# A change to a kernel

A Trainium2 kernel in Tile. Each change is traced through the code before it is run; then its result is given, and at the end why.

## The inputs

From the reference program:

~~~python
D_MODEL = 1024
BATCH = 1
SEQ = 512
DEPTH = 2
HEAD_DIM = 64
A_HEADS = 6
A_PATTERNS = ((128, 1), (512, 4), (2048, 16))
B_HEADS = 5
B_QK_DIM = 32
B_V_DIM = 64
C_HEADS = 5
C_Q_RANK = 192
C_KV_RANK = 128
C_NOPE_DIM = 64
C_ROPE_DIM = 32
C_V_DIM = 64
C_ROPE_THETA = 10000.0
ROPE_THETA = 500000.0
ROPE_FRACTION = 4
IN_COLS = (A_HEADS * HEAD_DIM, A_HEADS * HEAD_DIM, A_HEADS * HEAD_DIM,
           B_HEADS * 2 * B_QK_DIM, B_HEADS * 2 * B_QK_DIM, B_HEADS * B_V_DIM,
           C_Q_RANK, C_KV_RANK, C_ROPE_DIM)
IN_WIDTH = sum(IN_COLS)
MIX_WIDTH = A_HEADS * HEAD_DIM + B_HEADS * B_V_DIM + C_HEADS * C_V_DIM
N_EXPERTS = 16
CAPACITY_FACTOR = 2
EXPERT_FF = 1408
Q_BLOCK = 128
NORM_EPS = 1e-6
SUBLN_EPS = 1e-5
NEG_INF = -1e30
kernel_name = 'hybrid_dilated_diff_mla_ec_encoder'
_drawn_inputs = setup_inputs
def setup_inputs(seed: int = 0) -> dict:
    key = jax.random.key(seed)
    ks = jax.random.split(key, 24)
    f32 = jnp.float32
    def nrm(k, shape, fan_in):
        return jax.random.normal(k, shape, f32) * (fan_in ** -0.5)
    def gain(k, shape):
        return 1.0 + 0.02 * jax.random.normal(k, shape, f32)
    x = jax.random.normal(ks[0], (BATCH, SEQ, D_MODEL), f32)
    offsets = jax.random.randint(ks[1], (BATCH, 1), 0, 1024)
    positions = (jnp.arange(SEQ, dtype=jnp.int32)[None, :] + offsets).astype(jnp.int32)
    return {
        'x': x,
        'positions': positions,
        'attn_norm_g': gain(ks[2], (DEPTH, D_MODEL)),
        'w_in': nrm(ks[3], (DEPTH, D_MODEL, IN_WIDTH), D_MODEL),
        'lam_q1': 0.1 * jax.random.normal(ks[4], (DEPTH, B_QK_DIM), f32),
        'lam_k1': 0.1 * jax.random.normal(ks[5], (DEPTH, B_QK_DIM), f32),
        'lam_q2': 0.1 * jax.random.normal(ks[6], (DEPTH, B_QK_DIM), f32),
        'lam_k2': 0.1 * jax.random.normal(ks[7], (DEPTH, B_QK_DIM), f32),
        'diff_subln_g': gain(ks[8], (DEPTH, B_V_DIM)),
        'mla_q_norm_g': gain(ks[9], (DEPTH, C_Q_RANK)),
        'mla_w_uq': nrm(ks[10], (DEPTH, C_Q_RANK, C_HEADS * (C_NOPE_DIM + C_ROPE_DIM)), C_Q_RANK),
        'mla_kv_norm_g': gain(ks[11], (DEPTH, C_KV_RANK)),
        'mla_w_ukv': nrm(ks[12], (DEPTH, C_KV_RANK, C_HEADS * (C_NOPE_DIM + C_V_DIM)), C_KV_RANK),
        'dil_out_g': gain(ks[13], (DEPTH, A_HEADS * HEAD_DIM)),
        'mla_out_g': gain(ks[14], (DEPTH, C_HEADS * C_V_DIM)),
        'w_out': nrm(ks[15], (DEPTH, MIX_WIDTH, D_MODEL), MIX_WIDTH),
        'ffn_norm_g': gain(ks[16], (DEPTH, D_MODEL)),
        'w_router': nrm(ks[17], (DEPTH, D_MODEL, N_EXPERTS), D_MODEL),
        'w_gate': nrm(ks[18], (DEPTH, N_EXPERTS, D_MODEL, EXPERT_FF), D_MODEL),
        'w_up': nrm(ks[19], (DEPTH, N_EXPERTS, D_MODEL, EXPERT_FF), D_MODEL),
        'w_down': nrm(ks[20], (DEPTH, N_EXPERTS, EXPERT_FF, D_MODEL), EXPERT_FF),
        'final_norm_g': gain(ks[21], (D_MODEL,)),
    }
def setup_inputs(seed=0):
    import zlib
    import numpy as np
    out = dict(_drawn_inputs(seed))
    spreads = {}
    factors = {'lam_q1': 2.934,
     'lam_q2': 7.34,
     'lam_k2': 3.576,
     'diff_subln_g': 4.299,
     'mla_q_norm_g': 4.434,
     'mla_kv_norm_g': 2.698,
     'dil_out_g': 3.372,
     'mla_out_g': 3.927,
     'ffn_norm_g': 3.528,
     'final_norm_g': 2.776}
    for name, (base, spread) in spreads.items():
        noise = np.random.default_rng([zlib.crc32(name.encode()), seed]).standard_normal(out[name].shape)
        drawn = base * np.exp(spread * noise) if base else spread * noise
        out[name] = __import__('jax').numpy.asarray(drawn.astype(out[name].dtype))
    for name, factor in factors.items():
        out[name] = (out[name] * factor).astype(out[name].dtype)
    return out
~~~

## The kernel

This version passes the check below. Parts that the changes do not touch are left out, as marked.

~~~python
import math
from contextlib import ExitStack
import numpy as np
import concourse.bass as bass
import concourse.tile as tile
from concourse import mybir
from concourse.masks import make_identity
from concourse._compat import with_exitstack
F32 = mybir.dt.float32
F32R = mybir.dt.float32r
BF16 = mybir.dt.bfloat16
I32 = mybir.dt.int32
U32 = mybir.dt.uint32
AF = mybir.ActivationFunctionType
ALU = mybir.AluOpType
AX = mybir.AxisListType
PSUM = bass.MemoryType.PSUM
DRAM = bass.MemoryType.DRAM
P = 128
S = 512
D = 1024
L = 2
NT = S // P
KD = D // P
E = 16
FF = 1408
NJ = FF // P
CAP = 64
SLOT = 3072
RING = 3
SEQ = [0, 1, 4, 's0', 2, 3, 's2', 5, 6, 7, 9, 8, 'hx', 10, 11, 's1']
PAD = 168
AFTER = [[2, 3, 5, 8], [1, 5, 7, 10], [2, 3, 6, 9]]
H_ON = 'vvvvavaa'
L_ON = 'ppvvvvvv'
W_AT = [56, 59, 63, 65, 65, 66, 67, 68]
FILL = {65: 3, 66: 3, 67: 6, 68: 6, 69: 6, 70: 3, 71: 1, 72: 3, 73: 3, 74: 3, 75: 3, 76: 3, 62: 1}
SPLIT_IN = [2, 3, 2, 3] + [0, 2, 3] * 3 + [0] + [2, 3] * 4
LAG = 5
ON_DVE = [4, 9, 36, 45, 54]
OC_ON = 'aaaaaaaa'
HQ_ON = 'aaaap'
WHEN = [[(1, 0), (2, 6), (3, 2), (3, 2), (6, 0), (8, 6), (9, 2)], [(1, 0), (2, 6), (3, 2), (4, 2), (6, 2), (7, 6), (8, 4)]]
EVAC = (0, 1)
EXPS = (1, 3)
MIX = (1, 6)
TURN = 3
VALUES = (2, 6)
PREP = [-3, 8, 8, 0, 6]
PLAN = [(0, 1), (1, 1), (2, 2), (3, 2), (4, 2), (0, 0), (1, 2), (5, 2)]
PART_ON = 'vvav'
# ... lines 52 to 57 stand in the diff
FIRST_MARKS = 0
SCATTER_AT = (2, 4)
HALVED = 8
EASE = 5
RES = {}
DIRECT = (3,)
WARM_0 = ()
WARM_A = (256,)
WARM_C = (512, 512)
WARM_P = (512,)
WARM_B = {4: 512, 6: 256}
BOTH = 'aaaaaaaa2222222323333333'
def order_out():
    work = []
    for k in range(KD):
        work += [(t, k, "a") for t in range(3)] + [(0, k, "b"), (0, k, "c")]
        if k == KD - 2:
            work += [(1, q, part) for q in range(KD - 1) for part in "bc"]
    work += [(1, KD - 1, "b"), (1, KD - 1, "c")]
    ks = {"2": [4, 5, 2, 3, 0, 1, 6, 7], "3": [4, 5, 2, 3, 0, 1, 6, 7], "a": [4, 5, 6, 7, 0, 1, 2, 3]}
    for c in BOTH:
        k = ks[c].pop(0)
        work += [(3, k, "a")] if c == "a" else [(int(c), k, "b"), (int(c), k, "c")]
    n = len(work) - HALVED
    return [(*w, (0, 1)) for w in work[:n]] + [(*w, (h,)) for h in range(2) for w in work[n:]]
XT_ACT = ((3, 0), (3, 1))
GROUPS = ((0, 1), (2,), (3,))
PB = 9
RB = 24
SA = 64 ** -0.5
SB = 32 ** -0.5
SC = 96 ** -0.5
BIG = 1.0e30
TWO_PI = 6.283185
INV_A = [1.0, 0.193922758102417, 0.03760603070259094, 0.00729266507551074, 0.001414213445968926,
         0.00027424818836152554, 5.3182957344688475e-05, 1.0313385246263351e-05]
INV_B = [1.0, 0.03760603070259094, 0.001414213445968926, 5.3182957344688475e-05]
INV_C = [1.0, 0.5623413324356079, 0.3162277638912201, 0.17782793939113617, 0.10000000149011612,
         0.05623412877321243, 0.03162277862429619, 0.017782794311642647, 0.009999999776482582,
         0.005623413249850273, 0.003162277862429619, 0.0017782794311642647, 0.0010000000474974513,
         0.000562341301701963, 0.0003162277862429619, 0.00017782794020604342]
SHUF_A = [i ^ 8 if i < 16 else i for i in range(32)]
SHUF_B = [i ^ 4 if i < 8 else i for i in range(32)]
SHUF_C = [i ^ 16 for i in range(32)]
PG_Q, PG_KV, PG_MIX, PG_LAM, PG_WR, PG_FFN, PG_N = 0, 2, 3, 11, 139, 267, 283
CN_INV, CN_MIXS, CN_MIXE, CN_BS, CN_REST, CN_TOK, CN_N = 0, 1, 17, 81, 86, 89, 93
ORDER = [6, 11, 7, 12, 8, 13, 9, 14, 10, 15, 0, 1, 2, 3, 4, 5]
def twelve_bits(v, n):
    out, rest = [], v
    for _ in range(n):
        m, e = math.frexp(rest)
        piece = math.ldexp(math.floor(m * 4096.0), e - 12)
        out.append(piece)
        rest -= piece
    return out
@with_exitstack
def body(ctx, tc, x_in, pos, w_in, w_uq, w_ukv, w_out, w_gate, w_up, w_down, gatt, gfin, params, consts, band, sel, out):
    nc = tc.nc
    cp = ctx.enter_context(tc.tile_pool(name="cp", bufs=1))
    ring = ctx.enter_context(tc.tile_pool(name="ring", bufs=1, reuse_waits="tile"))
    pp = ctx.enter_context(tc.tile_pool(name="pp", bufs=8, space=PSUM))
    dp = ctx.enter_context(tc.tile_pool(name="dp", bufs=1, space=DRAM))
    uid = [0]
    def nm(s):
        uid[0] += 1
        return f"{s}_{uid[0]}"
    def bank():
        return pp.tile([P, 512], F32, tag="ps", name=nm("ps"))
    state = {"extra": None}
    def slot(tag):
        return ring.tile([P, SLOT], F32, tag=tag, name=nm("slot"))
    def load(src):
        v = state["extra"]()
        tc.keep_in_program_order(nc.sync.dma_start(v, src))
        return v[:, :FF], v[:, FF:]
    cn = cp.tile([P, CN_N], F32, name="cn")
    x = cp.tile([P, NT, D], F32, name="x")
    gcol = cp.tile([P, L, KD], F32, name="gcol")
    nc.sync.dma_start(gcol, gatt)
    mhalf = cp.tile([P, 8], F32, name="mhalf")
    nc.vector.memset(mhalf, -0.5)
    ident = cp.tile([P, P], F32, name="ident")
    make_identity(nc, ident)
# ... lines 141 to 146 left out
    xrow_d = [dp.tile([S, D], F32, name=f"xrow_d{l}") for l in range(L)]
# ... lines 148 to 151 left out
    def row_rstd(pool, ss, n, eps):
        v = pool.tile([P, 8], F32, tag="rr", bufs=RB, name=nm("v"))[:, :1]
        nc.vector.tensor_scalar(v, ss, 1.0 / n, eps, op0=ALU.mult, op1=ALU.add)
        return power(pool, v, 1)
    def make_angles(pool):
        iota_i = pool.tile([P, S], I32, tag="P", bufs=PB, name="iota_i")[:, :P]
# ... lines 158 to 161 left out
        w = [pool.tile([P, S], F32, tag="P", bufs=PB, name=f"tabw{i}").rearrange("p (a b) -> p a b", a=4) for i in range(2)]
        pi, ni = w[0][:, 0].bitcast(I32), w[0][:, 1].bitcast(I32)
# ... lines 164 to 177 left out
        def steps():
            yield tc.keep_in_program_order(V.tensor_copy(ang, pi))
            yield V.tensor_scalar(ang, ang, cn[:, CN_INV : CN_INV + 1], None, op0=ALU.mult)
            yield V.tensor_scalar(ah, ang, 4097.0, None, op0=ALU.mult)
# ... lines 182 to 184 left out
            yield V.tensor_scalar(f, ah, c[0], None, op0=ALU.mult)
            yield from frac(f)
            for part, piece in ((al, c[0]), (ah, c[1])):
                yield V.tensor_scalar(u, part, piece, None, op0=ALU.mult)
                yield from frac(u)
                yield V.tensor_add(f, f, u)
            yield V.tensor_scalar(ah, ah, c[2], None, op0=ALU.mult)
            yield V.scalar_tensor_tensor(ah, al, c[1], ah, op0=ALU.mult, op1=ALU.add)
# ... lines 193 to 196 left out
            yield V.tensor_scalar(f, f, 0.25, None, op0=ALU.add)
            yield from wrap(f)
        def sines():
            got = []
            for src, tag in ((f, "w0"), (u, "w1")):
                wide = pool.tile([P, S], F32, tag=tag, name=f"wide_{tag}")
                nc.gpsimd.memset(wide, 0.0)
                for t in range(NT):
                    q = slice(32 * t, 32 * t + 32)
                    nc.scalar.activation(wide[q, t * P : (t + 1) * P], src[q], AF.Sin, scale=TWO_PI)
# ... lines 207 to 209 left out
    def make_tables(tabs, sl, cs, sn):
        for i in range(6):
# ... lines 212 to 214 left out
            if i % 2 == 0:
                nc.vector.tensor_scalar(tabs[i][q], pt[q], cn[q, CN_REST + i // 2 : CN_REST + i // 2 + 1], None, op0=ALU.add)
# ... lines 217 to 219 left out
    def attention(l, ap, wk, op):
        lam_init = 0.8 - 0.6 * math.exp(-0.3 * l)
        tab_c = ap.tile([P, 2, S], F32, name="tab_c")
        pg = ap.tile([P, PG_N], F32, name="pg")
# ... lines 224 to 234 left out
        for tag, bufs, size in (("P", PB, S), ("st", 4, 4 * S), ("lq", 3, 8), ("lp", 4, 8), ("pad", 1, PAD), *((f"pt{i}", 1, 4 * S) for i in range(4)), ("rr", RB, 8), ("w0", 2, S), ("w1", 2, S), ("w2", 2, S), ("w3", 2, S), ("a", 2, E)):
            for _ in range(bufs):
                wk.tile([P, size], F32, tag=tag, bufs=bufs, name=nm("lay"))
        rb = wk.tile([P, S], F32, tag="P", bufs=PB, name="rb")
# ... lines 239 to 256 left out
        def fetch():
            if len(loaded) < len(plan):
                c0, n, _ = plan[len(loaded)]
                v = slot(f"s{(len(loaded) + 2) % RING}")[:, : KD * n].rearrange("p (k f) -> p k f", k=KD)
                cuts = (0, 128, n) if not loaded else (0, n)
                for a, b in zip(cuts, cuts[1:]):
                    tc.keep_in_program_order(nc.sync.dma_start(v[:, :, a:b], w_in[l, :, c0 + a : c0 + b].rearrange("(k p) f -> p k f", p=P)))
                    if l == 0 and not loaded and a == 0:
                        for t in range(NT):
                            tc.keep_in_program_order(nc.sync.dma_start(x[:, t, :], x_in[t * P : (t + 1) * P, :]))
# ... lines 267 to 271 left out
        nc.sync.dma_start(pg, params[l])
# ... lines 273 to 278 left out
        def split(i):
# ... lines 280 to 285 left out
            for a, m in cols:
                src = loaded[gi][:, ks[0] : ks[-1] + 1, a : a + m]
                nc.scalar.copy(w[:, 0, :, o : o + m], src)
                nc.vector.tensor_tensor(w[:, 1, :, o : o + m], src, w[:, 0, :, o : o + m].bitcast(F32), op=ALU.subtract)
                o += m
            return w, o
        def turn_x(t):
            for h in range(2):
                pt = bank()
                for k in range(4):
                    nc.tensor.transpose(pt[:, k * P : (k + 1) * P], x[:, t, (h * 4 + k) * P : (h * 4 + k + 1) * P], ident)
                gx = wk.tile([P, S], F32, tag="P", bufs=PB, name=nm("gx")).rearrange("p (k s) -> p k s", k=4)
                g = gcol[:, l, h * 4 : h * 4 + 4].unsqueeze(2).to_broadcast([P, 4, P])
                hv = xh[:, h * 4 : h * 4 + 4, t * P : (t + 1) * P]
                nc.vector.tensor_tensor(gx, pt.rearrange("p (k s) -> p k s", k=4), g, op=ALU.mult)
                nc.scalar.copy(hv, gx)
                nc.vector.tensor_tensor(xl[h][:, :, t * P : (t + 1) * P], gx, hv.bitcast(F32), op=ALU.subtract)
        def row_norms():
            ss = wk.tile([P, 8], F32, tag="rr", bufs=RB, name=nm("ss"))[:, :NT]
            for t in range(NT):
                junk = wk.tile([P, D], F32, tag="pt1", bufs=1, name=nm("junk"))
                op_ = nc.scalar.activation(junk, x[:, t, :], AF.Square, accum_out=ss[:, t : t + 1])
                tc.keep_in_program_order(op_)
            v = wk.tile([P, 8], F32, tag="rr", bufs=RB, name=nm("v"))[:, :NT]
            nc.vector.tensor_scalar(v, ss, 1.0 / D, 1e-6, op0=ALU.mult, op1=ALU.add)
            return power(wk, v, NT)
        def spread(r):
            b = bank()
            for t in range(NT):
                nc.tensor.transpose(b[:, t * P : (t + 1) * P], r[:, t : t + 1].to_broadcast([P, P]), ident)
            nc.scalar.copy(rb, b)
        def heat(n):
            if n:
                b = bank()
                for _ in range(n):
                    nc.tensor.matmul(b[:, :P], ident, ident, start=True, stop=True)
# ... lines 322 to 330 left out
        def get_lam():
            for i in range(2):
                a = PG_LAM + 64 * i
                tc.keep_in_program_order(nc.vector.tensor_mul(ljunk, pg[:, a : a + 32], pg[:, a + 32 : a + 64]))
                nc.vector.tensor_reduce(lam4[:, i : i + 1], ljunk, axis=AX.X, op=ALU.add)
# ... lines 336 to 338 left out
            tc.keep_in_program_order(nc.vector.tensor_mul(mixg, pg[:, PG_MIX : PG_MIX + 8], cn[:, CN_MIXS + 8 * l : CN_MIXS + 8 * l + 8]))
        def rope(ps, dst, lo, hi, cos, sin, scale, shuf):
            raw = wk.tile([P, S], F32, tag="w0", name=nm("raw"))
            nc.vector.scalar_tensor_tensor(raw[lo:hi], ps, scale, rb[lo:hi], op0=ALU.mult, op1=ALU.mult)
# ... lines 343 to 345 left out
            nc.gpsimd.tensor_tensor(rc[lo:hi], raw[lo:hi], cos[lo:hi], op=ALU.mult)
            nc.vector.tensor_tensor(sw[lo:hi], sw[lo:hi], sin[lo:hi], op=ALU.mult)
            nc.vector.tensor_tensor(dst, rc[lo:hi], sw[lo:hi], op=ALU.add)
# ... lines 349 to 353 left out
        def post_c(i, m):
            def go(b):
                n = min(m, 64) if i == 1 else m
                sq[i] = wk.tile([P, S], F32, tag="P", bufs=PB, name=nm("sq"))
                cqr[i] = wk.tile([P, S], F32, tag="P", bufs=PB, name=nm("cqr"))
                nc.vector.tensor_tensor(cqr[i][:n], b[:n], rb[:n], op=ALU.mult)
# ... lines 360 to 366 left out
        def c_sums():
            nc.gpsimd.tensor_tensor(sq[0][:64], sq[0][:64], sq[1][:64], op=ALU.add)
            ss = wk.tile([P, 8], F32, tag="rr", bufs=RB, name=nm("ss"))
            v = wk.tile([P, 8], F32, tag="rr", bufs=RB, name=nm("v"))
            for j, i, n in ((0, 0, 192), (4, 2, 128)):
                b = bank()
                for t in range(NT):
                    nc.tensor.transpose(b[:, t * P : (t + 1) * P], sq[i][:, t * P : (t + 1) * P], ident)
                nc.vector.tensor_reduce(ss[:, j : j + 4], b.rearrange("p (t c) -> p t c", t=NT), axis=AX.X, op=ALU.add)
                nc.vector.tensor_scalar(v[:, j : j + 4], ss[:, j : j + 4], 1.0 / n, 1e-6, op0=ALU.mult, op1=ALU.add)
            sq["r"] = power(wk, v, 8)
        def c_scale():
            for i0, i1, parts in ((0, 4, ((0, P, PG_Q), (1, 64, PG_Q + 1))), (4, 8, ((2, P, PG_KV),))):
                b = bank()
                for t in range(NT):
                    nc.tensor.transpose(b[:, t * P : (t + 1) * P], sq["r"][:, i0 + t : i0 + t + 1].to_broadcast([P, P]), ident)
                for i, n, g in parts:
                    nc.vector.scalar_tensor_tensor(cqn[i][:n], cqr[i][:n], pg[:n, g : g + 1], b[:n], op0=ALU.mult, op1=ALU.mult)
        def c_values():
            for t in range(NT):
                pv = bank()
                tc.keep_in_program_order(nc.tensor.matmul(pv[:, :320].rearrange("p (h c) -> p h c", h=5), cqn[2][:, t * P : (t + 1) * P], ukv[:, :, 64:128], start=True, stop=True))
                nc.scalar.copy(vC[:, t, :], pv[:, :320])
        def halves(roped):
            hi = wk.tile([P, S], F32R, tag="P", bufs=PB, name=nm("hi"))
            lo = wk.tile([P, S], F32R, tag="P", bufs=PB, name=nm("lo"))
# ... lines 393 to 415 left out
        def at(step, order, fn):
# ... lines 417 to 438 left out
        def head_C(h):
            qk = []
            def prep(n):
# ... lines 442 to 462 left out
                def turn_q():
                    keep["sw"] = sw = wk.tile([P, S], F32, tag="w1", name=nm("sw"))
                    nc.vector.stream_shuffle(sw[64:96], keep["q"][64:96], SHUF_C)
                    nc.gpsimd.tensor_tensor(keep["q"][64:96], keep["q"][64:96], tab_c[64:96, 0], op=ALU.mult)
                def mul_q():
                    V.tensor_tensor(keep["sw"][64:96], keep["sw"][64:96], tab_c[64:96, 1], op=ALU.mult)
                def add_q():
                    V.tensor_tensor(keep["q"][64:96], keep["q"][64:96], keep["sw"][64:96], op=ALU.add)
# ... lines 471 to 478 left out
                for d, o, fn in plan_:
                    at(n + d, o, fn)
# ... lines 481 to 492 left out
        def least(ps, mn, t):
            if t is None:
                nc.vector.tensor_reduce(mn, ps, axis=AX.X, op=ALU.min)
            else:
                o0 = 384 - t * P
                nc.vector.tensor_tensor_reduce(out=ps, in0=ps, in1=bandt[:, o0 : o0 + S], scale=1.0, scalar=3.0e38, op0=ALU.add, op1=ALU.min, accum_out=mn)
        def expo(ps, mn, lcol):
            e = wk.tile([P, S], F32, tag="P", bufs=PB, name=nm("P"))
            nc.scalar.activation(e, ps, AF.Exp, bias=mn, scale=-1.0, accum_out=lcol)
            return e
        def unit(n, score, masked, lcol, maps, keep):
# ... lines 504 to 519 left out
            def mix():
                nc.vector.reciprocal(ls[1], ls[1])
                nc.vector.scalar_tensor_tensor(ls[1], ls[1], neglam, lcol, op0=ALU.mult, op1=ALU.mult)
                nc.vector.scalar_tensor_tensor(es[0], es[1], ls[1], es[0], op0=ALU.mult, op1=ALU.add)
            at(n, 0, scores)
            at(n, 5, maxima)
            at(n + EXPS[0], EXPS[1], exps)
            if maps == 2:
                at(n + MIX[0], MIX[1], mix)
        units = [(m, i, t) for m in range(8) for t in range(NT) for i in range(2)]
        ent, pairs = {}, {}
        def turn(n):
# ... lines 532 to 534 left out
            for kc in range(NT):
                nc.tensor.transpose(b[:, kc * P : (kc + 1) * P], e[:, kc * P : (kc + 1) * P], ident)
# ... lines 537 to 543 left out
            at(n + LAG + EVAC[0], EVAC[1], evac)
        def values(m, s):
# ... lines 546 to 557 left out
            def back():
                keep["t"] = tk = bank()
                for t in range(NT):
                    nc.tensor.transpose(tk[:, t * P : (t + 1) * P], keep["o"][:, t * P : (t + 1) * P], ident)
# ... lines 562 to 564 left out
            def total():
                ss = wk.tile([P, 8], F32, tag="lp", bufs=4, name=nm("ss"))
                nc.vector.tensor_reduce(ss, keep["q"].rearrange("p (g c) -> p g c", c=64), axis=AX.X, op=ALU.add)
                nc.vector.scalar_tensor_tensor(ss, ss, 1.0 / 64, keep["l"], op0=ALU.mult, op1=ALU.add)
                keep["r"] = r = wk.tile([P, 8], F32, tag="lp", bufs=4, name=nm("r"))
                nc.gpsimd.tensor_tensor(r, ss, mhalf, op=ALU.pow)
            def scale():
                keep["y"] = y = wk.tile([P, S], F32, tag="w0", name=nm("y"))
                nc.vector.tensor_tensor(y.rearrange("p (g c) -> p g c", c=64), keep["t"].rearrange("p (g c) -> p g c", c=64), keep["r"].unsqueeze(2).to_broadcast([P, 8, 64]), op=ALU.mult)
            def forth():
                keep["b"] = b = bank()
                for t in range(NT):
                    nc.tensor.transpose(b[:, t * P : (t + 1) * P], keep["y"][:, t * P : (t + 1) * P], ident)
            def place():
                for i in range(2):
                    b, hi, lo = keep["b"][:, 256 * i : 256 * i + 256], oh[m][i], ol[m][i]
                    nc.scalar.activation(hi, b, AF.Copy, scale=mixg[:, m : m + 1])
                    nc.vector.scalar_tensor_tensor(lo, b, mixg[:, m : m + 1], hi.bitcast(F32), op0=ALU.mult, op1=ALU.subtract)
            for (d, o_), fn in zip(WHEN[m == 7], (copy, back, square, total, scale, forth, place)):
                at(s + d, o_, fn)
        for pos, h in enumerate(ORDER):
            first = 8 * (pos // 2)
            n = PREP[0] if pos == 0 else max(PREP[1], first - PREP[2]) if h < 11 else PREP[3] if pos == 3 else first - PREP[4]
            at(n, -1, lambda pos=pos, n=n: heads[pos][0](n))
# ... lines 589 to 595 left out
        def step(n):
            if 0 <= n < last:
                start(n)
            if 0 <= n - LAG < last:
                at(n, TURN, lambda n=n: turn(n - LAG))
                if units[n - LAG][1:] == (1, NT - 1):
                    at(n + VALUES[0], VALUES[1], lambda n=n: values(units[n - LAG][0], n + VALUES[0]))
# ... lines 603 to 609 left out
        held = []
        for i in range(len(chunks)):
# ... lines 612 to 631 left out
            if i == 2:
# ... lines 633 to 636 left out
                else:
                    for q in range(6):
                        rows = slice(0, P) if q < 4 else slice(64, 96)
                        nc.scalar.dma_start(tabs[q][rows], tab_d[q, rows])
# ... lines 641 to 656 left out
        late = op.tile([P, 16, 256], F32R, tag="big", name="oh")
        raw, wh, wl = {}, {}, {}
        def fetch_out(k0, k1, v, queue=nc.sync):
            for j in range(2):
                h, step_ = ORDER[2 * k0 + j], ORDER[2 * k0 + 2 + j] - ORDER[2 * k0 + j] if k1 > k0 + 1 else 1
                src = w_out[l].rearrange("(h r) d -> r h d", r=64)[:, h : h + (k1 - k0 - 1) * step_ + 1 : step_, :]
                queue.dma_start(v[64 * j : 64 * j + 64], src)
            for k in range(k0, k1):
                raw[k] = v[:, k - k0, :]
        va = slot("s0")[:, : 3 * D].rearrange("p (k f) -> p k f", k=3)
        vb = slot("s1")[:, : 3 * D].rearrange("p (k f) -> p k f", k=3)
# ... lines 668 to 670 left out
        soon = ring.tile([P, 12, 256], F32R, tag="s2", name=nm("oh"))
        oh = [(soon[:, m], late[:, m]) for m in range(KD)]
# ... lines 673 to 675 left out
        def split_w(k):
            if k % 2 == 0:
                lo = wk.tile([P, 2, D], F32R, tag="st", bufs=4, name=nm("wl"))
# ... lines 679 to 681 left out
            if k in (2, 4):
                hi = wk.tile([P, 2, D], F32R, tag=f"pt{k // 2 - 1}", bufs=1, name=nm("wh"))
                wh.update({k + i: cut(hi[:, i]) for i in range(2)})
            if k == 6:
                hi = ring.tile([P, 3, D], F32R, tag="s1", name=nm("wh"))
                wh.update({k + i: cut(hi[:, i]) for i in range(2)})
                ol.extend([(v[:, :256], v[:, 256:]) for v in cut(hi[:, 2])])
            for src, hi, lo in zip(cut(raw[k]), wh[k], cut(wl[k])):
                if H_ON[k] == "a":
                    nc.scalar.copy(hi, src)
                else:
                    nc.vector.tensor_copy(hi, src)
                (nc.gpsimd if L_ON[k] == "p" else nc.vector).tensor_tensor(lo, src, hi.bitcast(F32), op=ALU.subtract)
            if k == 2:
                fetch_out(6, 8, slot("s0")[:, : 2 * D].rearrange("p (k f) -> p k f", k=2), nc.gpsimd)
        for k in range(KD):
            at(W_AT[k], 7, lambda k=k: split_w(k))
        blocks = {}
        def product(t, k, parts="abc", halves=(0, 1)):
# ... lines 701 to 703 left out
            hi, lo = oh[k][t // 2][:, q], ol[k][t // 2][:, q]
# ... lines 705 to 713 left out
        def residual(t, h):
            n = 512 // RES.get((t, h), 1)
            for c in range(0, 512, n):
                xv = x[:, t, h * 512 + c : h * 512 + c + n]
                nc.vector.tensor_tensor(xv, blocks[t][1 + h][:, c : c + n], xv, op=ALU.add)
# ... lines 719 to 727 left out
    for l in range(L):
        with ExitStack() as es:
            ap = es.enter_context(tc.tile_pool(name=f"at{l}", bufs=1, reuse_waits="tile"))
# ... lines 731 to 737 left out
                    spots[tag] = [wk.tile([P, size], F32, tag=tag, **({"bufs": 1} if tag == "pt3" else {}), name=nm(name)), 0, size]
# ... lines 739 to 744 left out
            pg = cp.tile([P, 144], F32, tag="pgf", name=nm("pgf"))
            nc.gpsimd.dma_start(pg, params[l, :, PG_WR : PG_WR + 144])
            gf = pg[:, 128:136]
            wr = pg[:, 0:128].rearrange("p (k e) -> p k e", k=KD)
            tc.keep_in_program_order(nc.vector.tensor_tensor(wr, wr, gf.unsqueeze(2).to_broadcast([P, KD, E]), op=ALU.mult))
# ... lines 750 to 767 left out
            nc.vector.tensor_reduce(fold, ident.rearrange("p (g r e) -> p r e g", g=4, r=2)[:, 0], axis=AX.X, op=ALU.add)
# ... lines 769 to 780 left out
            def stats(t):
                v, r = rr(), rstds[:, t : t + 1]
                nc.vector.tensor_add(v, ss[t][:, 0:1], ss[t][:, 1:2])
                nc.vector.tensor_scalar(v, v, 1.0 / D, 1e-6, op0=ALU.mult, op1=ALU.add)
                nc.gpsimd.tensor_tensor(r, v, mhalf[:, :1], op=ALU.pow)
                rs[t] = r
            def logits(t, h):
# ... lines 788 to 791 left out
                for k in range(4):
                    nc.tensor.transpose(pt[:, k * P : (k + 1) * P], x[:, t, (h * 4 + k) * P : (h * 4 + k + 1) * P], ident)
                copy(xT, pt.rearrange("p (k s) -> p k s", k=4))
                def go():
# ... lines 796 to 802 left out
                    for k in range(4):
                        kk = 4 * h + k
                        nc.tensor.matmul(pl[t][32 * k : 32 * k + 32, E : E + P], pg[:, E * kk : E * kk + 32], xT[:, k, :], start=(h == 0), stop=(h == 1))
# ... lines 806 to 810 left out
            def choose(t):
# ... lines 812 to 818 left out
                nc.vector.tensor_scalar(a, a, asum, None, op0=ALU.mult)
                def go():
                    pa = bank()
                    nc.tensor.transpose(pa[:E, :P], a, ident)
# ... lines 823 to 829 left out
            def warm(widths, part=None):
# ... lines 831 to 833 left out
                if part is not None:
# ... lines 835 to 837 left out
            def best(h):
                for i in range(8):
                    o = (7 - i if h == 1 else i) * 8
                    v8 = vals[h][:, o : o + 8]
                    src, dst = (aff, spare)[i % 2][h], (spare, aff)[i % 2][h]
                    if h == 2 and i == 0:
                        src = last["aff"]
                    nc.vector.max(v8, src)
                    if i < 7:
                        nc.vector.match_replace(dst, v8, src, -1.0)
# ... lines 848 to 852 left out
                go[t, h] = logits(t, h)
            def add_up(t):
                if t < NT - 1:
                    go.pop((t, 0))()
                go.pop((t, 1))()
                go[t] = choose(t)
            def settle(t):
                go.pop(t)()
                if t == GROUPS[0][-1]:
                    best(0)
                if t == GROUPS[1][-1]:
                    best(1)
                    for j in range(8):
                        nc.gpsimd.tensor_copy(va[:, 7 - j : CAP : 8], vals[1][:, j:CAP:8])
            def hook(t):
                return [lambda: turn_x(t, 0)], [lambda: turn_x(t, 1), lambda: stats(t)], [lambda: add_up(t)], [lambda: settle(t)]
            def keep_rows(t):
                nc.gpsimd.dma_start(xrow_d[l][t * P : (t + 1) * P, :], x[:, t, :])
            def squares(t):
                keep_rows(t)
                for h in range(2):
                    square(t, h)
            a0, a1, a2 = hook(0), hook(1), hook(2)
            due = []
            for i, (t, k, part, halves) in enumerate(work):
                while due and due[0][0] <= i:
                    for fn in due.pop(0)[2]:
                        fn()
                product(t, k, part, halves)
                if all(q[0] != t for q in work[i + 1 :]):
                    if t < NT - 1:
                        squares(t)
                        due += [(i + 1 + d, t, fns) for d, fns in zip(AFTER[t], (a0, a1, a2)[t])]
                        due.sort(key=lambda q: q[:2])
                if i == len(work) - HALVED - 1:
                    square(NT - 1, 0)
                    turn_x(NT - 1, 0)
                if i == len(work) - HALVED - 1 + EASE:
                    go.pop((NT - 1, 0))()
            t = NT - 1
            warm(WARM_0)
            keep_rows(t)
            square(t, 1)
            turn_x(t, 1)
            for _, _, fns in due:
                for fn in fns:
                    fn()
            warm(WARM_A)
            stats(t)
            add_up(t)
            settle(t)
            warm(WARM_C)
            best(2)
            low = wide[:E, 3 * P : 3 * P + 1]
            nc.vector.tensor_max(va, vals[2], va)
            nc.vector.tensor_reduce(low, va, axis=AX.X, op=ALU.min)
            b = bank()
            nc.tensor.transpose(b[:, :E], low.to_broadcast([E, P]), ident[:E, :E])
            mask = wide[:, P : 2 * P].bitcast(BF16)[:, :P].rearrange("p (t c e) -> p t c e", t=NT, c=2)
            for c, op in enumerate((ALU.is_gt, ALU.is_equal)):
                nc.vector.tensor_tensor(mask[:, :, c, :], a_all, b[:, :E].unsqueeze(1).to_broadcast([P, NT, E]), op=op)
            b = bank()
            rank = b[:, :P].rearrange("p (t c e) -> p t c e", t=NT, c=2)
            flat = mask.rearrange("p t c e -> p t (c e)")
            nc.tensor.matmul(b[:, :P].rearrange("p (t q) -> p t q", t=NT), tri, flat, start=True, stop=False)
            for t in range(NT - 1):
                n = NT - 1 - t
                nc.tensor.matmul(b[:, P - 32 * n : P].rearrange("p (t q) -> p t q", t=n), every, flat[:, t : t + 1, :].to_broadcast([P, n, 32]), start=False, stop=False)
            for t in range(NT):
                nc.tensor.matmul(rank[:, :, 1, :], every, mask[:, t : t + 1, 0, :].to_broadcast([P, NT, E]), start=False, stop=(t == NT - 1))
            both = wide[:, :P].rearrange("p (t c e) -> p t c e", t=NT, c=2)
            nc.vector.scalar_tensor_tensor(both, rank, 1.0, mask, op0=ALU.add, op1=ALU.mult)
            nc.vector.tensor_tensor(code, both[:, :, 0, :], both[:, :, 1, :], op=ALU.add)
        with tc.tile_pool(name=f"fx{l}", bufs=1, reuse_waits="tile") as fx, tc.tile_pool(name=f"fw{l}", bufs=2, side="right", reuse_waits="tile") as fw:
            hold = {"n": 0}
            def wide():
                return fw.tile([P, 2 * FF], F32, tag="hx", bufs=1, name=nm("hx"))
            def xslot(i):
                return fx.tile([P, 2 * FF], F32, tag=f"x{i}", name=nm("xslot"))
            first_x = {i: xslot(i) for i in sorted(q for q in SEQ if isinstance(q, int))}
# ... lines 933 to 947 stand in the diff
            def chosen(dst, p, t0, t1):
                n = t1 - t0
                return nc.vector.tensor_tensor(
                    dst[:, t0:t1].rearrange("p t (e s) -> p t e s", e=2),
                    iota[:, 1:65].unsqueeze(1).unsqueeze(1).to_broadcast([P, n, 2, CAP]),
                    code[:, t0:t1, 2 * p : 2 * p + 2].unsqueeze(3).to_broadcast([P, n, 2, CAP]),
# ... lines 954 to 960 stand in the diff
                    if t < 2:
                        nc.scalar.activation(at_[:, t], at_[:, t], AF.Copy, scale=rstds[:, t : t + 1])
                    elif t % 2 == 0:
                        q = at_[:, t : t + 2]
                        nc.vector.tensor_tensor(q, q, rstds[:, t : t + 2].unsqueeze(2).to_broadcast([P, 2, P]), op=ALU.mult)
                return at_
            def fill(at_, xe, k0, n, pin=False):
                b = bank()
                for k in range(n):
                    c = (k0 + k) * P
                    for t in range(NT):
                        made = nc.tensor.matmul(b[:, k * P : (k + 1) * P], x[:, t, c : c + P], at_[:, t], start=(t == 0), stop=(t == NT - 1))
                        if pin:
# ... lines 974 to 980 stand in the diff
                for t in range(NT):
                    nc.tensor.matmul(g[:, 0:4], o3[:, t].bitcast(F32), info[:, t, p, :], start=(t == 0), stop=(t == NT - 1))
                for t in range(NT):
# ... lines 984 to 1002 stand in the diff
            def results(p, bs):
                hx = wide()
                yh, yl = hx[:, 0:D].bitcast(F32R), hx[:, D : 2 * D].bitcast(F32R)
                for h in range(2):
                    q = slice(h * 512, h * 512 + 512)
                    nc.scalar.activation(yh[:, q], bs[h], AF.Copy, scale=gates[:, p : p + 1])
                    nc.vector.scalar_tensor_tensor(yl[:, q], bs[h], gates[:, p : p + 1], yh[:, q].bitcast(F32), op0=ALU.mult, op1=ALU.subtract)
                return yh, yl
            def scatter(oh, ys, t0):
                for t in (t0, t0 + 1):
                    for h in range(2):
                        b = bank()
                        for part in ys:
                            tc.keep_in_program_order(nc.tensor.matmul(b, oh[:, t * P : (t + 1) * P], part[:, h * 512 : h * 512 + 512], start=(part is ys[0]), stop=(part is ys[1])))
                        xv = x[:, t, h * 512 : h * 512 + 512]
                        nc.vector.tensor_tensor(xv, b, xv, op=ALU.add)
            def take_x(t, h):
                whole[t, h] = bank()
                nc.tensor.matmul(whole[t, h], ident, x[:, t, h * 512 : h * 512 + 512], start=True, stop=False)
            cuts = ((0, 46), (46, 46), (92, 36))
            pending = None
            xe, xg = gathered(), places(0)
            warm(WARM_P)
            for f in EARLY[0]:
                fill(xg, xe, *f)
            ohs = {}
            for p in range(8):
                acc = []
                for w in (w_gate, w_up):
                    bs = [bank() for _ in cuts]
                    acc.append(bs)
                    for k in range(KD):
                        ws = load(w[l, p, k])
                        for b, (q0, qn) in zip(bs, cuts):
                            for i in range(2):
                                tc.keep_in_program_order(nc.tensor.matmul(b[64 * i : 64 * i + 64, : qn * NJ], xe[:, k, 64 * i : 64 * i + 64], ws[i][:, q0 * NJ : (q0 + qn) * NJ], start=(k == 0), stop=(k == KD - 1)))
                        if w is w_gate and p == 0:
                            for f in EARLY[k + 1] if k + 1 < len(EARLY) else ():
                                fill(xg, xe, *f, pin=True)
                            if k == FIRST_MARKS:
# ... lines 1043 to 1054 stand in the diff
                    hv = hh[:, :, q0 : q0 + qn].rearrange("p j q -> p q j")
                    nc.scalar.activation(hv, g[:, : qn * NJ].rearrange("p (q j) -> p q j", j=NJ), AF.Silu)
                    nc.vector.tensor_tensor(hv, u[:, : qn * NJ].rearrange("p (q j) -> p q j", j=NJ), hv, op=ALU.mult)
                if p < 7:
                    nxt = gathered()
                    for k0 in (0, 4):
                        turn_rows(rows, nxt, k0)
                for j0, n in ((0, 4), (4, 4), (8, 3)):
                    b = bank()
                    for q in range(n):
                        nc.tensor.transpose(b[:, q * P : (q + 1) * P], hh[:, j0 + q, :], ident)
                    nc.vector.tensor_copy(hT[:, j0 : j0 + n, :], b[:, : n * P].rearrange("p (q s) -> p q s", q=n))
                bs = [bank(), bank()]
                ahead = [(t, h) for t in range(NT - 1) for h in range(2)] if p == 7 else []
                whole = {}
                for lo in range(0, NJ * D, FF):
                    hi = lo + FF
                    ws = load(w_down[l, p, lo // FF])
                    e = lo
                    while e < hi:
                        j, h = e // D, e % D // 512
                        z = min(hi, (e // 512 + 1) * 512)
                        for i in range(2):
                            tc.keep_in_program_order(nc.tensor.matmul(bs[h][64 * i : 64 * i + 64, e % 512 : e % 512 + z - e], hT[:, j, 64 * i : 64 * i + 64], ws[i][:, e - lo : z - lo], start=(j == 0), stop=(j == NJ - 1)))
                        e = z
                    if ahead and lo > 0:
                        take_x(*ahead.pop(0))
                ys = results(p, bs)
                if p < 7:
                    pending = ohs.pop(p), ys
                    xe = nxt
            yh, yl = ys
            oh = ohs.pop(7)
            def put(t, h):
                alone = (t, h) not in whole
                if alone:
                    whole[t, h] = bank()
                for part in (yh, yl):
                    nc.tensor.matmul(whole[t, h], oh[:, t * P : (t + 1) * P], part[:, h * 512 : h * 512 + 512], start=(alone and part is yh), stop=(part is yl))
                return alone
            if l < L - 1:
                for t in range(NT):
                    for h in range(2):
                        xv = x[:, t, h * 512 : h * 512 + 512]
                        if put(t, h):
                            nc.vector.tensor_tensor(xv, whole[t, h], xv, op=ALU.add)
                        else:
                            (nc.scalar.copy if END_ON[2 * t + h] == "a" else nc.vector.tensor_copy)(xv, whole[t, h])
            else:
                rows = [slot(f"s{i}") for i in range(RING)]
                gt = rows[0][:, 0:D]
                nc.scalar.dma_start(gt, gfin.to_broadcast([P, D]))
                outs = [rows[1 + t // 2][:, t % 2 * D : (t % 2 + 1) * D] for t in range(NT)]
                rs = cp.tile([P, 4, NT], F32, name="rs")
                def total(t, h):
                    if (t, h) not in whole:
                        take_x(t, h)
                    put(t, h)
                    nc.scalar.activation(outs[t][:, h * 512 : h * 512 + 512], whole[t, h], AF.Square, scale=D ** -0.5, accum_out=rs[:, h, t : t + 1])
                def norm(t):
                    nc.vector.tensor_scalar(rs[:, 2, t : t + 1], rs[:, 0, t : t + 1], rs[:, 1, t : t + 1], 1e-6, op0=ALU.add, op1=ALU.add)
                    nc.gpsimd.tensor_tensor(rs[:, 3, t : t + 1], rs[:, 2, t : t + 1], mhalf[:, :1], op=ALU.pow)
                def scale_out(t):
                    for h in range(2):
                        q = slice(h * 512, h * 512 + 512)
                        nc.vector.scalar_tensor_tensor(outs[t][:, q], whole[t, h], rs[:, 3, t : t + 1], gt[:, q], op0=ALU.mult, op1=ALU.mult)
                        (nc.sync if h == 0 else nc.scalar).dma_start(out[t * P : (t + 1) * P, q], outs[t][:, q])
                for t in range(NT):
                    total(t, 0)
                    total(t, 1)
                    norm(t)
                    if t > 0:
                        scale_out(t - 1)
                scale_out(NT - 1)
            state["extra"] = None
def shape_constants():
    f32 = np.float32
    consts = np.zeros((P, CN_N), f32)
    for g in range(4):
        consts[32 * g : 32 * g + 28, CN_INV] = INV_A + INV_B + INV_C
# ... lines 1135 to 1159 left out
_INS = ["x", "positions", "w_in", "mla_w_uq", "mla_w_ukv", "w_out", "w_gate", "w_up", "w_down", "gatt", "gfin", "params", "consts", "band", "sel"]
def lay_out(inputs):
    a = {k: np.ascontiguousarray(np.asarray(v)) for k, v in inputs.items()}
    got = {k: a[k] for k in ("w_in", "mla_w_uq", "mla_w_ukv", "w_out")}
    for k in ("w_gate", "w_up"):
        got[k] = np.ascontiguousarray(a[k].reshape(L, E // 2, 2, KD, P, FF).transpose(0, 1, 3, 4, 2, 5)).reshape(L, E // 2, KD, P, 2 * FF)
    got["w_down"] = np.ascontiguousarray(a["w_down"].reshape(L, E // 2, 2, P, KD, FF).transpose(0, 1, 4, 3, 2, 5)).reshape(L, E // 2, KD, P, 2 * FF)
    got["x"] = a["x"].reshape(S, D)
    got["positions"] = a["positions"].reshape(1, S)
    got["gatt"] = np.ascontiguousarray(a["attn_norm_g"].reshape(L, KD, P).transpose(2, 0, 1))
    got["gfin"] = a["final_norm_g"].reshape(1, D)
# ... lines 1171 to 1185 left out
def kernel(**inputs):
# ... lines 1187 to 1195 left out
    args.append(nc.dram_tensor("out_0_dram", (S, D), F32, kind="ExternalOutput").ap())
# ... lines 1197 to 1199 left out
    return r.results[0]["out_0_dram"].reshape(1, S, D)
~~~

## The check

Each version is built for the chip and then run in the instruction-level simulator with its race detector on. The run must end, and the outputs must be finite and agree with the reference within bounds. A version can fail by a data race, a semaphore race, a deadlock, NaN or inf, wrong values, a read of memory that it has not written, or a refusal by the build. The simulator fills memory that was never written with NaN and refuses most reads of bytes that still belong to an earlier tile. Tile gives a tile its slot at its first write; tiles of one tag take their slots in the order in which the code first writes them, while other ready work may be reordered; a deadlock over slots is found when the kernel is built.

## Change 1, to the kernel above

~~~diff
--- before.py
+++ after.py
@@ -52,6 +52,8 @@
 START = [[6, 0, 2, 6, 4], [2, 0, 0, 4, 2]]
 EARLY = [[(0, 1)], [(1, 1), (2, 1)], [(3, 1)], [], []]
 HALF_AT = 3
+ROWS_IN = 7
+ROWS_AT = 2
 END_ON = 'avavav'
 MARK_AT = 6
 VALUES_AT = 9
@@ -933,15 +935,15 @@
             def extra():
                 n = hold["n"]
                 hold["n"] += 1
-                again = [q for q in SEQ if q not in (0, "hx")]
+                again = [q for q in SEQ if q not in (ROWS_IN, "hx")]
                 which = SEQ[n] if n < len(SEQ) else again[(n - len(SEQ)) % len(again)]
                 if isinstance(which, int):
                     return first_x.pop(which) if which in first_x else xslot(which)
                 return wide() if which == "hx" else slot(which)[:, : 2 * FF]
             state["extra"] = extra
-            slots = fw.tile([P, 144], F32, tag="slots", bufs=1, name=nm("slots"))
-            info = slots[:, 0:128].rearrange("p (t g i) -> p t g i", t=NT, g=8)
-            token, scales = slots[:, 128:136].bitcast(I32), slots[:, 136:144]
+            slots = fw.tile([P, 16], F32, tag="slots", bufs=1, name=nm("slots"))
+            info = pg[:, 0:128].rearrange("p (t g i) -> p t g i", t=NT, g=8)
+            token, scales = slots[:, 0:8].bitcast(I32), slots[:, 8:16]
             nc.gpsimd.tensor_copy(info[:, :, :, 0:2], a_all.rearrange("p t (g i) -> p t g i", i=2))
             nc.gpsimd.tensor_copy(info[:, :, :, 2], cn[:, CN_TOK : CN_TOK + NT].unsqueeze(2).to_broadcast([P, NT, 8]))
             nc.gpsimd.tensor_copy(info[:, :, :, 3], rstds.unsqueeze(2).to_broadcast([P, NT, 8]))
@@ -954,7 +956,7 @@
                     op=ALU.is_equal,
                 )
             def places(p):
-                at_ = fw.tile([P, S], F32R, tag="oh", bufs=2, name=nm("at")).bitcast(F32).rearrange("p (t s) -> p t s", t=NT)
+                at_ = fw.tile([P, S], F32R, tag="oh", bufs=3, name=nm("at")).bitcast(F32).rearrange("p (t s) -> p t s", t=NT)
                 for t in (0, 2):
                     chosen(at_, p, t, t + 2)
                 for t in range(NT):
@@ -974,7 +976,7 @@
                             tc.keep_in_program_order(made)
                 nc.vector.tensor_tensor(xe[:, k0 : k0 + n, :], b[:, : n * P].rearrange("p (k s) -> p k s", k=n), gf[:, k0 : k0 + n].unsqueeze(2).to_broadcast([P, n, P]), op=ALU.mult)
             def marks(p):
-                oh = fw.tile([P, S], F32R, tag="oh", bufs=2, name=nm("oh"))
+                oh = fw.tile([P, S], F32R, tag="oh", bufs=3, name=nm("oh"))
                 o3 = oh.rearrange("p (t s) -> p t s", t=NT)
                 tc.keep_in_program_order(chosen(o3, p, 0, NT))
                 b, g = bank(), bank()
@@ -984,19 +986,25 @@
                     nc.tensor.transpose(b[:, t * P : (t + 1) * P], o3[:, t].bitcast(F32), ident)
                 for i in range(2):
                     nc.vector.tensor_copy(gates[64 * i : 64 * i + 64, p : p + 1], g[64 * i : 64 * i + 64, i : i + 1])
-                nc.vector.tensor_copy(token[:, p : p + 1], g[:, 2:3])
+                if p > 0:
+                    nc.vector.tensor_copy(token[:, p : p + 1], g[:, 2:3])
+                else:
+                    nc.vector.tensor_scalar(token[:, p : p + 1], g[:, 2:3], 2.0, 1.0, op0=ALU.mult, op1=ALU.add)
                 nc.vector.tensor_copy(scales[:, p : p + 1], g[:, 3:4])
                 nc.vector.tensor_copy(oh, b)
                 return oh
             def fetch_rows(p):
-                v = xslot(0)[:, :D]
-                nc.gpsimd.indirect_dma_start(v, None, xrow_d[l][:, :], bass.IndirectOffsetOnAxis(token[:, p : p + 1], 0))
+                if p > 0:
+                    v, src = xslot(ROWS_IN)[:, :D], xrow_d[l][:, :]
+                else:
+                    v, src = fw.tile([P, S], F32R, tag="oh", bufs=3, name=nm("rows")).bitcast(F32), xrow_d[l].rearrange("t (h d) -> (t h) d", h=2)
+                nc.gpsimd.indirect_dma_start(v, None, src, bass.IndirectOffsetOnAxis(token[:, p : p + 1], 0))
                 nc.scalar.activation(v, v, AF.Copy, scale=scales[:, p : p + 1])
                 return v
-            def turn_rows(v, xe, k0):
+            def turn_rows(v, xe, k0, c0=0):
                 b = bank()
                 for k in range(4):
-                    tc.keep_in_program_order(nc.tensor.transpose(b[:, k * P : (k + 1) * P], v[:, (k0 + k) * P : (k0 + k + 1) * P], ident))
+                    tc.keep_in_program_order(nc.tensor.transpose(b[:, k * P : (k + 1) * P], v[:, (k0 - c0 + k) * P : (k0 - c0 + k + 1) * P], ident))
                 nc.vector.tensor_tensor(xe[:, k0 : k0 + 4, :], b.rearrange("p (k s) -> p k s", k=4), gf[:, k0 : k0 + 4].unsqueeze(2).to_broadcast([P, 4, P]), op=ALU.mult)
             def gathered():
                 return fw.tile([P, KD, P], F32, tag="xe", bufs=1, name=nm("xe"))
@@ -1043,12 +1051,15 @@
                                 ohs[0] = marks(0)
                                 rows = fetch_rows(0)
                             if k == HALF_AT:
-                                turn_rows(rows, xe, 4)
+                                turn_rows(rows, xe, 4, 4)
                         if w is w_gate and k in SCATTER_AT and pending is not None:
                             scatter(*pending, 2 * SCATTER_AT.index(k))
                         if w is w_gate and k == MARK_AT and p < 7:
                             ohs[p + 1] = marks(p + 1)
-                            rows = fetch_rows(p + 1)
+                            if p > 0:
+                                rows = fetch_rows(p + 1)
+                        if w is w_up and k == ROWS_AT and p == 0:
+                            rows = fetch_rows(1)
                 hx = wide()
                 hh, hT = hx[:, :FF].rearrange("p (j q) -> p j q", j=NJ), hx[:, FF:].rearrange("p (j s) -> p j s", j=NJ)
                 for g, u, (q0, qn) in zip(acc[0], acc[1], cuts):
~~~

### Trace

1. The diff, hunk by hunk.
- Constants: `ROWS_IN = 7`, `ROWS_AT = 2`.
- `extra`: `again` leaves out `ROWS_IN` instead of 0; `slots` shrinks to `[P, 16]`; `info` moves into `pg[:, 0:128]`; `token`, `scales` become `slots[:, 0:8]`, `slots[:, 8:16]`.
- `places`, `marks`: tag `"oh"` goes from 2 to 3 bufs.
- `marks(0)`: the token becomes `2 * g + 1`, written to I32 from PSUM.
- `fetch_rows`: p > 0 gathers into tag `x7`; p = 0 gathers a half row into a new `"oh"` tile `rows`.
- `turn_rows`: column offset `c0`; the `HALF_AT` call passes 4.
- `fetch_rows(1)` moves from `w_gate`, k = 6 to `w_up`, k = 2.

2. Does `info` overwrite live bytes of `pg`? `pg` is the `cp` tile of tag `"pgf"`, 144 columns, loaded per layer. `wr = pg[:, 0:128]` is read by the router matmul as `pg[:, E * kk : E * kk + 32]`; for kk = 7 that is columns 112 to 144. All those matmuls are traced in `logits`, before the `fx` pools open. `cp` is still open and Tile orders the GpSimd writes after those reads on the same tile. `gf = pg[:, 128:136]` lies outside 0:128. The three copies fill i = 0:2, 2 and 3, so `info[:, t, p, :]` is fully written before `marks`. In layer 1 the DMA `nc.gpsimd.dma_start(pg, ...)` refills a new tile of the tag after the last reader. Closed by the column bounds.

3. Size of `slots`: 8 I32 tokens and 8 scales, 16 columns. `token[:, p]` and `scales[:, p]` are written in `marks(p)` ahead of `fetch_rows(p)`. For the moved call, `marks(1)` runs at `w_gate` k = 6, before `w_up` k = 2.

4. The half-row index. `"t (h d) -> (t h) d", h=2` gives 1024 rows of 512; row 2t + 1 is columns 512:1024 of token t. For t = 0 the index is 1, for t = 511 it is 1023, in bounds. The value is an exact integer in fp32, and the output conversion to I32 is the one the earlier `tensor_copy` needed; one PSUM input only. An empty slot has g = 0 and fetches row 1, written by `keep_rows(0)`, then scaled by 0. `turn_rows(rows, xe, 4, 4)` reads `v[:, 0:128]` to `v[:, 384:512]`, features 512 to 1023, into `xe[:, 4:8]` times `gf[:, 4:8]`. `EARLY` fills k = 0, 1, 2, 3. The call at k = 3 precedes the matmuls at k = 4. The values match.

5. Is the `rows` tile legal? It is declared F32R but accessed only through `.bitcast(F32)`: gather destination F32, source F32, so no cast. The gather is issued from GpSimd into SBUF. The Trainium skill, in "DMA: Bandwidth & Descriptors", says a float32r destination always casts, and that casts belong to GpSimd; either reading is allowed on this queue. Its consumers are an in-place ScalarE copy and fp32 transposes, no float32r matmul.

6. Tag `"oh"` with 3 slots, in first-write order: `at` (places), oh0, `rows`, oh1, oh2, and so on.
- `at`, oh0, `rows` take the three slots by k = 0.
- `at` is last read by `fill` of `EARLY[2]` at k = 1; `rows` by `turn_rows` at k = 3.
- oh1 at k = 6 takes a freed slot; live: oh0, oh1.
- p = 1: oh0 is read by `scatter` at k = 2 and 4; oh2 comes at k = 6 with a slot free.
- p = 6: oh5 is scattered, oh6 and oh7 live. p = 7: oh6 scattered, oh7 read in `put`.
Never more than three are live, and each release precedes its successor in trace order.

7. The weight ring. `SEQ` has 16 entries: loads 0 to 7 (gate) use x0, x1, x4, s0, x2, x3, s2, x5; loads 8 to 15 (up) use x6, x7, x9, x8, hx, x10, x11, s1. So x7 is the weight for `w_up` k = 1, popped from `first_x`. Had `fetch_rows(1)` stayed at gate k = 6, it would first write a second `x7` tile before load 9 and hold the slot until `turn_rows` after the up loop: a cycle. The move to k = 2 is traced after load 9 and after its matmuls at k = 1. The gather waits for those matmuls, which do not depend on it. Write order on `x7`: load 9, rows 1, rows 2, up to rows 7.

8. `again` now is 0, 1, 4, s0, 2, 3, s2, 5, 6, 9, 8, 10, 11, s1: 14 entries, as before. Loads 16 to 23 (down, p = 0; 11264 / 1408 = 8) use x0 to x5; load 30 returns to x0; the last load is 191, index 175 % 14 = 7, x5. `x7` never recurs as a weight. `x0` is no longer used by `fetch_rows`, so each new x0 tile waits only on the matmuls of the previous one. Loads are in program order on `nc.sync`, and from load 16 on each waits for its slot on earlier matmuls.

9. Rows for p ≥ 1. `fetch_rows(2)` at p = 1, gate k = 6, needs `x7` released by `turn_rows(rows, nxt, k0)` at the end of p = 0, traced earlier. The name `rows` at that point holds rows 1, reassigned at `w_up` k = 2 after rows 0 was consumed at gate k = 3. The test `w is w_up and k == ROWS_AT and p == 0` is indented at the level of the k body, so it fires once. `v` of `[P, D]` matches `xrow_d[l][:, :]`.

10. Neighbours of the moved instructions. The ScalarE scale of rows 1 now precedes the Silu of p = 0; it waits on the gather, which waits on k = 1 matmuls and `token[:, 1]`, neither of which depends on the Silu. On GpSimd the gather follows the `info` copies and the first gather. `turn_rows(rows, nxt, ...)` writes the single `"xe"` slot after the last up matmul, unchanged. PSUM bank counts are unchanged, and no explicit wait is removed.

11. Space. `fw` gains one `"oh"` slot, 2048 bytes, and loses 128 × 4 = 512 bytes of `slots`: +1536 bytes a partition. The large parts: `x` 16384, ring 3 × 12288 = 36864, `fx` 12 × 11264 = 135168, `hx` 11264, `xe` 4096, `"oh"` 6144; sum 209920. Against about 208 KiB (the Trainium skill's "SBUF — State Buffer") about 2,900 remain. Printed small tiles: `ident` 512, `cn` 372, `pg` 576, `gcol` 64, `mhalf` 32, `slots` 64, `rs` 64: 1684, total 211604, leaving about 1,200. The allocations of `iota`, `tri`, `every`, `code`, `a_all`, `gates` are left out, so the total cannot be closed, and no overflow is shown.

12. Weighing. No race, cycle or wrong index follows from the printed lines. The riskiest new access is the gather into `x7`, closed by `if w is w_up and k == ROWS_AT and p == 0`, which places it after the k = 1 matmuls. The open risk is SBUF space, within about 1.2 KB before the omitted tiles; that would be a refusal by the build. The forecast is a pass, with a refusal as the likeliest alternative.

Verdict before the run: it passes the check (chance of passing: 62 in 100).

### Result

The version passed the check. It also gave the right result on a Trainium2 chip.

## Why change 1 passed

A near version deadlocked:

~~~text
DeadlockException: Deadlock detected!
Tile pgf_1916_8546 (needed by I-8547, InstDMACopy from kernel.py::747) is waiting for a slot of tag 'pgf' of pool 'cp' (bufs=1); all of that tag's slots are held by pgf_726_2942.
Tile xslot_782_3328 (needed by I-3485, InstDMACopy from kernel.py::132) is waiting for a slot of tag 'x6' of pool 'fx0' (bufs=1); all of that tag's slots are held by xslot_809_3470.
If the tiles on a line above must be live at the same time, raise bufs= for their tag or give some of them another tag.
  line 1204, in kernel: with tile.TileContext(nc) as tc:
~~~

From that version to this one:

~~~diff
--- before.py
+++ after.py
@@ -53,5 +53,6 @@
 EARLY = [[(0, 1)], [(1, 1), (2, 1)], [(3, 1)], [], []]
 HALF_AT = 3
-ROWS_IN = 6
+ROWS_IN = 7
+ROWS_AT = 2
 END_ON = 'avavav'
 MARK_AT = 6
@@ -1056,5 +1057,8 @@
                         if w is w_gate and k == MARK_AT and p < 7:
                             ohs[p + 1] = marks(p + 1)
-                            rows = fetch_rows(p + 1)
+                            if p > 0:
+                                rows = fetch_rows(p + 1)
+                        if w is w_up and k == ROWS_AT and p == 0:
+                            rows = fetch_rows(1)
                 hx = wide()
                 hh, hT = hx[:, :FF].rearrange("p (j q) -> p j q", j=NJ), hx[:, FF:].rearrange("p (j s) -> p j s", j=NJ)
~~~

The weakest place is the gather of `fetch_rows(1)` into a one-slot weight tag. The deciding rule comes from the check's statement on Tile: a tile gets its slot at its first write, and one tag's tiles are first written in code order.

In `SEQ`, x6 is load 8 and x7 is load 9, the `w_up` weights for k = 0 and 1. The near version had `ROWS_IN = 6` and called `fetch_rows(1)` at `w_gate`, `k == MARK_AT` (6), before load 8. The gathered tile, likely `xslot_809_3470`, took x6 and could free it only in `turn_rows(rows, nxt, k0)`. That call is traced after the `w_up` matmuls, and `tc.keep_in_program_order` holds its transposes, the last readers of the gathered tile, behind them. Those matmuls needed load 8, `xslot_782_3328`, waiting for `'x6'` as the message says. The `pgf` line is likely a consequence: layer 0 never releases `pg`.

`if w is w_up and k == ROWS_AT and p == 0` puts the gather at k = 2, after load 9 and its matmuls, and `again` drops `ROWS_IN` thereafter. The original kernel was safe because x0 is load 0, written before any gather. `ROWS_IN = 7` without the move would likely deadlock too (not run). The chip run also gave the right result.

The trace in hindsight. Step 7 decided it: it placed x7 at load 9, described the cycle that the near version shows on x6, and named the move to k = 2 as what breaks it (the line with `ROWS_AT` is quoted in steps 9 and 12). The counts of steps 8 and 11 recount correctly (14 entries, 175 % 14 = 7; 209920, 211604).

Three steps rested partly on left-out lines. Step 2 relied on the omitted parts of `logits` and other uses of `pg`. Step 4 took `CN_TOK` to hold the token index. Step 11 could not add `iota`, `tri`, `code` and `gates`. The pass settles the space doubt: the build found room. It also accepted the F32R `rows` tile and the I32 `tensor_scalar` output.

To carry over. When a scratch tile borrows a one-slot tag from a weight ring, list that tag's first writes in code order. Check that the borrower is written after the ring's pending load and that its last reader does not depend on a load still waiting for the slot.
